# A change to a kernel

A Trainium2 kernel in Tile. Each change is traced through the code before it is run; then its result is given, and at the end why.

## The inputs

From the reference program:

~~~python
D_MODEL = 1024
BATCH = 1
SEQ = 512
DEPTH = 2
CHUNK = 64
HEAD_DIM = 64
N_HEADS_ATTN = 8
N_IDX_HEADS = 4
IDX_DIM = 64
TOPK_MAX = 256
Q_BLOCK = 64
N_HEADS_RET = 4
N_HEADS_MLSTM = 4
CONV_WIDTH = 4
ROPE_THETA = 10000.0
N_EXPERTS = 16
N_GROUPS = 4
EXPERTS_PER_GROUP = N_EXPERTS // N_GROUPS
TOP_K_EXPERTS = 2
D_FF_EXPERT = 256
LN_EPS = 1e-5
MIX_ATTN = N_HEADS_ATTN * HEAD_DIM
MIX_RET = N_HEADS_RET * HEAD_DIM
MIX_MLSTM = N_HEADS_MLSTM * HEAD_DIM
D_MIX = MIX_ATTN + MIX_RET + MIX_MLSTM
DEEPNORM_ALPHA = (2.0 * DEPTH) ** 0.25
DEEPNORM_BETA = (8.0 * DEPTH) ** -0.25
SPLIT_SIZES = (
    MIX_ATTN, MIX_ATTN, MIX_ATTN,
    N_IDX_HEADS * IDX_DIM, IDX_DIM, N_IDX_HEADS,
    MIX_RET, MIX_RET, MIX_RET, MIX_RET,
    MIX_MLSTM, MIX_MLSTM, MIX_MLSTM, MIX_MLSTM,
    N_HEADS_MLSTM, N_HEADS_MLSTM,
)
IN_PROJ_WIDTH = sum(SPLIT_SIZES)
SPLIT_OFFSETS = tuple(int(v) for v in np.cumsum((0,) + SPLIT_SIZES)[:-1])
SPLIT_POINTS = SPLIT_OFFSETS[1:]
GRID_W = 64
def setup_inputs(seed=0):
    out = dict(first_inputs(seed))
    for name, value in second_inputs(seed + 1).items():
        if name != "x":
            out[name + "_2"] = value
    return out
def setup_inputs(seed=0):
    import zlib
    import numpy as np
    out = dict(_drawn_inputs(seed))
    spreads = {}
    factors = {'i_bias': 64.0,
     'conv_b': 5.723,
     'ln_mix_g': 3.057,
     'ln_ffn_g': 3.157,
     'ln_ffn_b': 3.092,
     'norm_mix_w_2': 2.736,
     'norm_ffn_w_2': 2.711,
     'ab_sgu_norm_w_2': 7.111,
     'ab_sgu_b_2': 7.255,
     'ab_rel_bias_2': 7.294,
     'cd_decay_w_fwd_2': 3.802,
     'cd_decay_b_fwd_2': 8.0,
     'cd_decay_w_bwd_2': 3.22,
     'cd_decay_b_bwd_2': 8.0,
     'cd_head_norm_w_2': 8.0}
    for name, (base, spread) in spreads.items():
        noise = np.random.default_rng([zlib.crc32(name.encode()), seed]).standard_normal(out[name].shape)
        drawn = base * np.exp(spread * noise) if base else spread * noise
        out[name] = jnp.asarray(drawn.astype(out[name].dtype))
    for name, factor in factors.items():
        out[name] = (out[name] * factor).astype(out[name].dtype)
    return out
~~~

## The kernel

This version passes the check below. Parts that the changes do not touch are left out, as marked.

~~~python
import math
from contextlib import ExitStack, contextmanager
import numpy as np
import concourse.bass as bass
import concourse.tile as tile
from concourse import mybir
F32 = mybir.dt.float32
F32R = mybir.dt.float32r
I32 = mybir.dt.int32
AF = mybir.ActivationFunctionType
OP = mybir.AluOpType
AX = mybir.AxisListType
# ... lines 13 to 64 left out
    same = (p[:, None] // 64) == (p[None, :] // 64)
# ... lines 66 to 76 left out
class K:
    def __init__(s, ctx, tc, I):
        s.tc, s.nc, s.I, s.ctx = tc, tc.nc, I, ctx
        P = lambda name, bufs, **kw: ctx.enter_context(tc.tile_pool(name=name, bufs=bufs, **kw))
        s.con = P("con", 1)
        s.ring = P("ring", 2)
        s.big = P("big", 1)
        s.wk = P("wk", 2)
        s.mx = None
        s.pg = P("pg", 2, space=PSUM)
        s.pt = P("pt", 2, space=PSUM)
        s.ps = P("ps", 2, space=PSUM)
        s.po = P("po", 1, space=PSUM)
        s.pf = P("pf", 1, space=PSUM)
# ... lines 91 to 103 left out
    def phase(s, name, a=4, b=7, w=5):
        s.cnt = (a, b, w)
        with s.tc.tile_pool(name=name, bufs=1, reuse_waits="tile") as p:
            s.mx = p
            yield p
        s.mx = None
# ... lines 110 to 112 left out
    def t(s, pool, shape, dt, tag, bufs=None):
        kw = {} if bufs is None else {"bufs": bufs}
        return pool.tile(shape, dt, tag=tag, name=s.name(tag + "_"), **kw)
# ... lines 116 to 119 left out
    def W(s, *shape):
        return s.slot("W", 512, s.cnt[2], shape)
    def S5(s):
        return s.slot("S", 1280, 2, (1280,))
    def slot(s, tag, size, bufs, shape, dt=F32):
# ... lines 125 to 138 left out
    def later(s, n):
        p = s.tc.cur_priority
        s.tc.cur_priority = p + n
        yield
# ... lines 143 to 192 left out
    def gemm_tok(s, hT, w, tts, n, evac):
        per = min(512 // n, 2)
        groups = [tts[i:i + per] for i in range(0, len(tts), per)]
        ps = [s.t(s.pg, [128, 512], F32, "g")[:, :len(g) * n].rearrange("p (t n) -> p t n", n=n) for g in groups]
        s.blocks(hT, w, [(p[:, i], slice(tt * 128, tt * 128 + 128), i == 0, tt == g[-1]) for g, p in zip(groups, ps) for i, tt in enumerate(g)], True)
        for g, p in zip(groups, ps):
            evac(g[0], p)
    def gemm_first(s, hT, units, tts, halves=False):
        parts = []
        banks = [(s.pg, "g"), (s.pg, "g"), (s.pt, "t"), (s.pt, "t")]
# ... lines 203 to 215 left out
    def gemm_first_feat(s, hT, units, n):
        banks = [s.t(pool, [128, 512], F32, tag)[:, :n] for pool, tag in ((s.pg, "g"), (s.pg, "g"), (s.pt, "t"), (s.pt, "t"))]
# ... lines 218 to 224 left out
    def gemm_feat(s, hT, w, t0, n, evac):
        nf = w[0][0].shape[1] // 128
        ps = [s.t(s.pg, [128, 512], F32, "g")[:, :n] for _ in range(nf)]
        h = [x[:, :, t0:t0 + n] for x in hT]
        s.blocks(h, w, [(p, slice(f * 128, f * 128 + 128), True, True) for f, p in enumerate(ps)], False)
        for f, p in enumerate(ps):
# ... lines 231 to 236 left out
    def pt4(s, pool=None):
        pool = pool or s.ps
        tag = {id(s.pt): "t", id(s.ps): "s", id(s.po): "o", id(s.pf): "f"}[id(pool)]
        return s.t(pool, [128, 512], F32, tag).rearrange("p (a b) -> p a b", a=4)
    def rstd(s, out, var, eps, n):
        nc = s.nc
        ve = s.t(s.wk, [128, 16], F32, "ve", 2)
        nc.vector.tensor_scalar(ve[:, :n], var, eps, None, op0=OP.add)
        nc.gpsimd.tensor_tensor(out, ve[:, :n], s.mhalf[:, :n], op=OP.pow)
    def setup(s):
        nc, con, I = s.nc, s.con, s.I
# ... lines 248 to 257 left out
        with s.phase("setup"):
# ... lines 259 to 277 left out
    def setup_c(s, rows):
# ... lines 279 to 297 left out
        s.par = con.tile([128, 40], F32, name="par")
        nc.vector.tensor_copy(s.par, p[:, 2, 64:104])
# ... lines 300 to 306 left out
        mult = s.nc.vector.tensor_tensor
# ... lines 308 to 311 left out
    def affine(s, eng, tt, g, b, sl=slice(0, 1024)):
# ... lines 313 to 315 left out
    def setup_rope(s):
        nc, wk, con = s.nc, s.mx, s.b1
        invf = s.invf
        pi = s.t(wk, [128, 4], I32, "posi", 1)
        nc.sync.dma_start(pi, s.I["positions"][0].rearrange("(t p) -> p t", p=128))
        pf = s.t(wk, [128, 4], F32, "posf", 1)
        nc.vector.tensor_copy(pf, pi)
        mk = lambda: s.t(wk, [128, 4, 32], F32, "ang", 4)
        ang, nn, r = mk(), mk(), mk()
        nc.vector.tensor_tensor(ang, pf[:, :, None].to_broadcast([128, 4, 32]),
# ... lines 326 to 348 left out
        for comp, kind, rows, add in comps:
# ... lines 350 to 358 left out
    def ada_unit(s, key, w, cs, comp, rows, add, j, out):
# ... lines 360 to 366 left out
        p = s.t(s.pf, [128, 512], F32, "f")
# ... lines 368 to 371 left out
        part = s.t(s.wk, [128, 256], F32, "adap", 1)
# ... lines 373 to 376 left out
        for i, r in enumerate(rows):
            if out[i] is None:
                out[i] = s.t(s.wk, [128, 8], F32, "adaf", 2)
# ... lines 380 to 382 left out
            if j == 3 and len(m.shape) == 1:
                nc.tensor.transpose(q[:8, 128:256], out[i], s.ident)
                row = s.t(s.wk, [8, 128], F32, "adar", 1)
                nc.vector.tensor_copy(row, q[:8, 128:256])
                nc.sync.dma_start(m.rearrange("(d p) -> d p", p=128), row)
    def bcast(s, vec, tag, bufs=1):
# ... lines 389 to 397 left out
    def feat_half(s, hT, src, tt, h, scale=None, shift=None):
        s.feat(hT, [src[:, i * 128:i * 128 + 128] for i in range(4)], tt, 4 * h, scale, shift)
    def feat(s, hT, src, tt, d0, scale=None, shift=None):
# ... lines 401 to 437 left out
    def headnorm(s, x, eps=1e-5):
        nc = s.nc
        st = s.t(s.wk, [128, 3, 16], F32, "hn", 2)
# ... lines 441 to 449 left out
    def index_scores(s, iqT, ikT, iw):
# ... lines 451 to 454 left out
        for qt in range(1, 4):
            W = 128 * (qt + 1)
            c = sc[:, OFF[qt]:OFF[qt] + W]
            for h in range(4):
                b = (h % 2) * 64
                p = s.t(s.ps, [128, 512], F32, "s")
# ... lines 461 to 470 left out
    def topk_mask(s, sc):
        nc = s.nc
        for qt in range(1, 4):
            c = sc[:, OFF[qt]:OFF[qt] + 128 * (qt + 1)]
            m8 = s.t(s.wk, [128, 8], F32, "m8", 2)
# ... lines 476 to 481 left out
    def dsa(s, qT, kT, v, nm, out):
        nc = s.nc
        for qt in range(4):
            W = 128 * (qt + 1)
            po = s.t(s.po, [128, 512], F32, "o")
            st = s.t(s.wk, [128, 3, 8], F32, "dst", 2)
            def head(h):
                b = (h % 2) * 64
                p = s.t(s.pt, [128, 512], F32, "t")
# ... lines 491 to 495 left out
                yield from s.attend(W, e, st, h, [v[:, i, h * 64:h * 64 + 64] for i in range(qt + 1)], po)
            s.staggered(head(h) for h in range(8))
            out(qt, s.attend_end(po, st))
    def quad(s, h, qT, kT, v, dv, weight, y, st):
        nc = s.nc
        b = (h % 2) * 64
        for lt in range(4):
            n = 512 - 128 * lt
            p = s.t(s.ps, [128, 512], F32, "s")
# ... lines 505 to 507 left out
        py = s.t(s.ps, [128, 512], F32, "s")
# ... lines 509 to 537 left out
    def gates(s, l, ikw):
        nc = s.nc
        bi = s.t(s.wk, [128, 8], F32, "gbias", 1)
# ... lines 541 to 543 left out
        g = s.t(s.wk, [128, 4, 8], F32, "gpre", 1)
        nc.vector.tensor_tensor(g, ikw[:, :, 68:76], bi[:, None, :].to_broadcast([128, 4, 8]), op=OP.add)
        lf = s.t(s.wk, [128, 4, 4], F32, "glf", 1)
        ab = s.t(s.wk, [128, 4, 4], F32, "gab", 1)
# ... lines 548 to 576 left out
    def mlstm(s, qT, kT, v, mo, a, em, M, o):
        nc = s.nc
        y = s.B(4, 4, 65)
        for h in range(4):
            pm = s.t(s.ps, [128, 512], F32, "s")
# ... lines 582 to 595 left out
        dn = s.t(s.wk, [128, 4, 4], F32, "mden", 1)
        d2 = s.t(s.wk, [128, 4, 4], F32, "mden2", 1)
# ... lines 598 to 612 left out
    def b1_mixer(s, l):
        nc, I = s.nc, s.I
# ... lines 615 to 664 left out
        av = s.A(4, 512)
        for half in range(2):
            tokmajor(av[:, :, 256 * half:256 * half + 256], [(C_AV + 256 * half, 256)])
# ... lines 668 to 670 left out
        s.dsa(aT[0], aT[1], av, nm, lambda qt, oq: nc.gpsimd.dma_start(od[qt * 128:qt * 128 + 128, 0:512], oq))
# ... lines 672 to 712 left out
        for tt in range(4):
# ... lines 714 to 716 left out
        for tt in range(4):
# ... lines 718 to 725 left out
        for tt in range(4):
# ... lines 727 to 734 left out
        for tt in tts:
# ... lines 736 to 739 left out
    def normalize(s, t, act=False):
        nc = s.nc
        mv = s.t(s.wk, [128, 4], F32, "lnmv", 2)
        if act:
            d = s.W(512)
            sums = s.t(s.wk, [128, 4], F32, "lnsum", 2)
# ... lines 746 to 753 left out
        else:
            st = s.t(s.wk, [128, 2, 6], F32, "lnst", 2)
# ... lines 756 to 774 left out
    def route(s, scale, shift):
        nc, wk = s.nc, s.mx
        small = lambda tag, *sh: s.t(s.mx, [128] + list(sh), F32, tag, 1)
        wr = small("rwr", 8, 32)
# ... lines 779 to 784 left out
        pp = s.pt4(s.po)
        ps = s.t(s.ps, [128, 512], F32, "s")
        pss = ps[:, :64].rearrange("p (t e) -> p t e", t=4)
        for tt in range(4):
            ts = slice(tt * 128, tt * 128 + 128)
            for half in range(2):
                p = s.transposes([s.x[tt][:, half * 512 + i * 128:half * 512 + i * 128 + 128] for i in range(4)], (s.ps, s.pt)[half])
                s.scaled(h[tt][:, 4 * half:4 * half + 4], p, 4 * half, scale, shift)
        for tt in range(4):
# ... lines 794 to 839 left out
        for tt in range(4):
            tt_(cum[:, tt + 1], cum[:, tt], es[:, tt], op=OP.add)
        pp = s.t(s.ps, [128, 512], F32, "s")
# ... lines 843 to 845 left out
        slot = small("rslot", 4, 16)
# ... lines 847 to 853 left out
        t2 = small("rt2", 2, 4, 16)
        idxf = small("ridxf", 2, 4)
        tt_(t2, kv, slot[:, None].to_broadcast([128, 2, 4, 16]), op=OP.mult)
        nc.vector.tensor_reduce(idxf.rearrange("p k t -> p (k t)"), t2.rearrange("p k t e -> p (k t) e"), axis=AX.X, op=OP.add)
        load = small("rload", 1)
        loadi = s.t(wk, [128, 1], I32, "rloadi", 1)
        gate = small("rgate", 2, 4)
        src = s.t(s.mx, [128, 2, 4], I32, "rsrc", 1)
        def rest():
            nc.vector.tensor_reduce(load, pp[:, 64:80], axis=AX.X, op=OP.max)
            nc.vector.tensor_copy(loadi, load)
            tt_(t2, kv, sc[:, None].to_broadcast([128, 2, 4, 16]), op=OP.mult)
            nc.vector.tensor_reduce(gate.rearrange("p k t -> p (k t)"), t2.rearrange("p k t e -> p (k t) e"), axis=AX.X, op=OP.add)
# ... lines 867 to 884 left out
        for tt in range(4):
# ... lines 886 to 907 left out
    def expert(s, l, e, yg, gf):
        nc, I = s.nc, s.I
        hh, hl = s.hT
        js = slice((e % 4) * 128, (e % 4) * 128 + 128)
        p = s.t(s.ps, [128, 512], F32, "s")
# ... lines 913 to 920 left out
        pt = s.transposes([hid[:, i * 128:i * 128 + 128] for i in range(2)], s.po)
        dh = s.t(s.mx, [128, 2, 128], F32R, "eh", 2)
        dl = s.t(s.mx, [128, 2, 128], F32R, "el", 2)
        nc.scalar.copy(dh, pt)
        nc.vector.tensor_sub(dl, pt, dh.bitcast(F32))
        w = s.wunit([I["w_down"][l][e].rearrange("(k p) n -> p k n", p=128)], 2, 1024)
        y = s.t(s.mx, [128, 1024], F32, "y", 2)
        for half in range(2):
            p = s.t(s.pt, [128, 512], F32, "t")
# ... lines 930 to 961 left out
        for tt in range(4):
# ... lines 963 to 973 left out
        for tt in range(4):
# ... lines 975 to 1006 left out
        for tt in range(4):
# ... lines 1008 to 1011 left out
        for tt in range(4):
# ... lines 1013 to 1016 left out
    def norm_scale(s, i, ffn, row):
        x = s.con.tile([128, 8], F32, name=s.name("nsc"))
        c = 16 * ffn + 8 * i
        s.nc.vector.tensor_tensor(x, s.mod[("b", i), 4 if ffn else 1, row], s.par[:, c:c + 8], op=OP.mult)
        return x
    def rms_rows(s, ss, n, cols):
        nc = s.nc
        nc.vector.tensor_scalar(ss, ss, 1.0 / cols, None, op0=OP.mult)
        s.rstd(ss, ss, 1e-6, n)
    def rms_tile(s, xt):
        nc = s.nc
        ss = s.t(s.wk, [128, 1], F32, "rmss", 2)
        y = s.B(1024)
        nc.scalar.activation(y, xt, AF.Square, accum_out=ss)
        s.rms_rows(ss, 1, 1024)
        nc.scalar.mul(y, xt, ss)
# ... lines 1033 to 1036 left out
        for tt in range(len(xs) if isinstance(xs, list) else xs.shape[0] // 128):
            if isinstance(xs, list):
                x = xs[tt]
            else:
                x = s.B(1024)
                s.nc.sync.dma_start(x, xs[tt * 128:tt * 128 + 128])
            y = s.rms_tile(x)
            for h in range(2):
                s.feat_half(hT, y[:, 512 * h:512 * h + 512], tt, h, sc, sh)
    def load_rows(s, dram, nt):
        xs = []
        for tt in range(nt):
            x = s.B(1024)
            s.nc.sync.dma_start(x, dram[tt * 128:tt * 128 + 128])
            xs.append(x)
        return xs
    def add_out(s, xs, gate, dram):
        nc = s.nc
        def evac(tt, sl, p):
            t = s.W(512)[:, :sl.stop - sl.start]
            nc.vector.tensor_tensor(t, p, gate[:, sl], op=OP.mult)
            nc.vector.tensor_tensor(xs[tt][:, sl], xs[tt][:, sl], t, op=OP.add)
            if sl.stop == 1024 and dram is not None:
                nc.sync.dma_start(dram[tt * 128:tt * 128 + 128], xs[tt])
        return evac
    def sgu(s, oT, u, v, nt):
        nc, I = s.nc, s.I
        ss = s.t(s.wk, [128, 4], F32, "sguss", 1)
        for tt in range(nt):
            q = s.W(512)
            nc.scalar.activation(q, v[:, tt], AF.Square, accum_out=ss[:, tt:tt + 1])
        s.rms_rows(ss[:, :nt], nt, 512)
        for tt in range(nt):
            nc.vector.scalar_tensor_tensor(v[:, tt], v[:, tt], ss[:, tt:tt + 1], s.sgunw, op0=OP.mult, op1=OP.mult)
            p = s.t(s.ps, [128, 512], F32, "s")
            for g in range(4):
                nc.tensor.matmul(p[:, g * 128:g * 128 + 128], s.sguT[:, g, :], v[:, tt, g * 128:g * 128 + 128], start=True, stop=True)
            a = s.W(512)
            for g in range(4):
                gs = slice(g * 128, g * 128 + 128)
                nc.vector.scalar_tensor_tensor(a[:, gs], p[:, gs], s.par[:, 36 + g:37 + g], u[:, tt, gs], op0=OP.add, op1=OP.mult)
            s.feat_half(oT, a, tt, 0)
    def ab_setup(s):
        nc, I = s.nc, s.I
        s.sgunw = s.t(s.mx, [128, 512], F32, "sgunw", 1)
        nc.sync.dma_start(s.sgunw, rows128(I["ab_sgu_norm_w_2"][0]))
        raw = s.W(4, 128)
        nc.sync.dma_start(raw, I["ab_sgu_w_2"][0].rearrange("g p q -> p g q"))
        s.sguT = s.t(s.mx, [128, 4, 128], F32, "sguT", 1)
        nc.scalar.copy(s.sguT, s.transposes([raw[:, g, :] for g in range(4)]))
    def ab_proj(s, hT, nt):
        nc = s.nc
        w = s.I["ab_w_in_2"][0]
        n = nt * 128
        tts = range(nt)
        u = s.A(4, 512)
        v = s.A(4, 512)
        def gelu(i):
            return lambda t0, p: nc.scalar.activation((u, v)[i // 2][:, t0:t0 + 2, (i % 2) * 256:(i % 2) * 256 + 256], p, AF.Gelu_apprx_tanh)
        s.gemm_first(hT, [(s.wcols(w, [(256 * i, 256)]), 256, gelu(i)) for i in range(2)], tts)
        for i in (2, 3):
            s.gemm_tok(hT, s.wcols(w, [(256 * i, 256)]), tts, 256, gelu(i))
        qT = s.A(4, 512)
        kT = s.A(4, 512)
        def qdst(a, p):
            if nt == 2:
                return a, p
            return a.rearrange("p (t r c) -> p r t c", t=4, r=8), p.rearrange("p (r t c) -> p r t c", t=4, r=8)
        for i in range(4):
            wu = s.wcols(w, [(1024 + 256 * i, 256)])
            if i < 2:
                s.gemm_feat(hT, wu, 0, n, lambda f, p: nc.scalar.mul(*qdst(qT[:, 2 * i + f, :n], p), -0.125))
            else:
                s.gemm_feat(hT, wu, 0, n, lambda f, p: nc.scalar.copy(kT[:, 2 * i - 4 + f, :n], p))
        va = s.A(4, 512)
        for i in range(2):
            wu = s.wcols(w, [(2048 + 256 * i, 256)])
            s.gemm_tok(hT, wu, tts, 256, lambda t0, p: nc.scalar.copy(va[:, t0:t0 + 2, 256 * i:256 * i + 256], p))
        return u, v, qT, kT, va
    @staticmethod
# ... lines 1117 to 1123 stand in the diff
        nc.scalar.activation(e[:, :W], e[:, :W], AF.Exp, bias=st[:, 0, h:h + 1], scale=-1.0, accum_out=st[:, 2, h:h + 1])
        yield
        nb = W // 128
        pp = s.transposes([e[:, i * 128:i * 128 + 128] for i in range(nb)], s.pt)
        et = s.V(4, 128)
        (nc.scalar.copy if h % 2 else nc.vector.tensor_copy)(et[:, :nb, :], pp)
        yield
        for i in range(nb):
            nc.tensor.matmul(po[:, h * 64:h * 64 + 64], et[:, i, :], vs[i], start=i == 0, stop=i == nb - 1)
    def attend_end(s, po, st):
        nc = s.nc
        nc.vector.reciprocal(st[:, 1, :], st[:, 2, :])
        oq = s.V(512)
        nc.vector.tensor_tensor(oq.rearrange("p (h d) -> p h d", h=8), po.rearrange("p (h d) -> p h d", h=8),
                                st[:, 1, :, None].to_broadcast([128, 8, 64]), op=OP.mult)
        return oq
    def ab_ctx(s, ctx, ctx_out):
        nc = s.nc
        s.ab_setup()
        s.zero256 = s.t(s.mx, [128, 256], F32, "zero256", 1)
        nc.vector.memset(s.zero256, 0.0)
        hT = s.new_hT()
        s.rms_feat(hT, ctx, 0, 0, 1)
        u, v, qT, kT, va = s.ab_proj(hT, 2)
        nc.sync.dma_start(s.kc, kT[:, :, 0:256])
        nc.sync.dma_start(s.vc, va[:, 0:2, :])
        oT = s.new_hT()
        s.sgu(oT, u, v, 2)
        for qt in range(2):
            po = s.t(s.po, [128, 512], F32, "o")
            st = s.t(s.wk, [128, 3, 8], F32, "dst", 2)
            def head(h):
                b = (h % 2) * 64
                p = s.t(s.ps, [128, 512], F32, "s")
                nc.tensor.matmul(p[:, :256], qT[b:b + 64, h // 2, qt * 128:qt * 128 + 128], kT[b:b + 64, h // 2, 0:256],
                                 start=True, stop=True)
                e = s.V(512)
                nc.vector.tensor_tensor_reduce(e[:, :256], p[:, :256], s.zero256, op0=OP.add, op1=OP.min, scale=1.0,
                                               scalar=3.0e38, accum_out=st[:, 0, h:h + 1])
                yield from s.attend(256, e, st, h, [va[:, i, h * 64:h * 64 + 64] for i in range(2)], po)
            s.staggered(head(h) for h in range(8))
            s.feat_half(oT, s.attend_end(po, st), qt, 1)
        g = s.bcastB(s.mod[("b", 0), 2, 1])
        xs = s.load_rows(ctx, 2)
        s.out_proj(oT, s.I["ab_w_out_2"][0], range(2), s.add_out(xs, g, ctx_out))
    def ab_layer(s):
        nc, I = s.nc, s.I
        s.ab_setup()
        hT = s.new_hT()
        g, b = s.bcastB(I["ln_ffn_g"][1]), s.bcastB(I["ln_ffn_b"][1])
        for tt in range(4):
            s.affine(nc.vector, tt, g, b)
        s.rms_feat(hT, s.x, 0, 0, 0)
        u, v, qT, kT, va = s.ab_proj(hT, 4)
        vd = s.dr.tile([T, 512], F32, name="vd")
        nc.sync.dma_start(vd.rearrange("(t p) c -> p t c", p=128), va)
        kc = s.B(4, 256)
        vc = s.B(2, 512)
        nc.sync.dma_start(kc, s.kc)
        nc.sync.dma_start(vc, s.vc)
        oT = s.new_hT()
        s.sgu(oT, u, v, 4)
        grid = lambda a: a.rearrange("p (r c) -> p r c", c=64)
        hh, hl = oT
        for ct in range(4):
            c0 = 16 * ct
            k0 = (0, 8, 24, 32)[ct]
            bias = s.t(s.mx, [128, 9, 256], F32, "bias", 1)
            nc.sync.dma_start(bias[:, 0:8, :], I["c_relbias"][(0, 1, 1, 2)[ct]])
            nc.vector.memset(bias[:, 8, :], 0.0)
            mk = s.t(s.mx, [128, 256], F32, "namask", 1)
            nc.sync.dma_start(mk, I["c_namask"][ct])
            nc.gpsimd.tensor_tensor(bias[:, 0:8, :], mk[:, None, :].to_broadcast([128, 8, 256]), bias[:, 0:8, :], op=OP.subtract)
            vw = s.t(s.mx, [128, 2, 512], F32, "vw", 2)
            for i in range(2):
                for r in range(4):
                    t0 = (4 * i + r) * 64 + k0
                    nc.sync.dma_start(vw[32 * r:32 * r + 32, i, :], vd[t0:t0 + 32, :])
            po = s.t(s.po, [128, 512], F32, "o")
            st = s.t(s.wk, [128, 3, 8], F32, "dst", 2)
            def head(h):
                b = (h % 2) * 64
                p = s.t(s.ps, [128, 512], F32, "s")
# ... lines 1207 to 1215 left out
                yield from s.attend(512, e, st, h, [vw[:, 0, hs], vw[:, 1, hs], vc[:, 0, hs], vc[:, 1, hs]], po)
            s.staggered(head(h) for h in range(8))
            oq = s.attend_end(po, st)
            pt = s.transposes([oq[:, i * 128:i * 128 + 128] for i in range(4)])
            cols = lambda a: a.rearrange("p k (r c) -> p k r c", c=64)[:, 4:8, :, c0:c0 + 16]
            src = pt.rearrange("p k (r c) -> p k r c", c=16)
# ... lines 1222 to 1227 left out
        nc, I = s.nc, s.I
# ... lines 1229 to 1273 left out
    def decays(s, al, nt, chunk, d):
        nc, I = s.nc, s.I
# ... lines 1276 to 1278 left out
        p = s.pt4(s.pt)
        for tt in range(nt):
# ... lines 1281 to 1285 left out
        for hp in range(2):
            z = s.t(s.ps, [128, 512], F32, "s")
            nc.tensor.matmul(z[:, :n], dw[:, hp * 128:hp * 128 + 128], aT[:16, :n], start=True, stop=True)
            zb = s.W(512)[:, :n]
            nc.vector.tensor_scalar(zb, z[:, :n], s.par[:, 32 + 2 * d + hp:33 + 2 * d + hp], None, op0=OP.add)
# ... lines 1291 to 1321 left out
    def cd_states(s, al, kT, v):
        nc = s.nc
        s0 = s.t(s.mx, [128, 2, 2, 128], F32, "s0", 1)
        for d in range(2):
# ... lines 1326 to 1336 left out
            p = s.t(s.ps, [128, 512], F32, "s")
# ... lines 1338 to 1347 left out
        for tt in range(4):
# ... lines 1349 to 1358 left out
    def cd_layer(s, ctx):
        nc, I = s.nc, s.I
# ... lines 1361 to 1371 left out
        al = s.t(s.mx, [128, 4, 32], F32, "al", 1)
        def first(tt, p):
            nc.scalar.copy(al[:, tt], p[:, 0, 256:])
            nc.scalar.copy(r0[:, tt], p[:, 0, :256])
        qkT = []
        for i in range(2):
            r0 = s.B(4, 256)
            if i == 0:
                s.gemm_first(hT, [(s.wcols(w, [(512, 256), (2048, 32)]), 288, first)], range(4))
            else:
                s.gemm_tok(hT, s.wcols(w, [(768, 256)]), range(4), 256, lambda t0, p: nc.scalar.copy(r0[:, t0:t0 + 2], p))
            r1 = s.B(4, 256)
            s.axial(r1, r0)
            qk = s.B(2, 512)
            s.tok_to_feat(qk, r1, 2, 0.125 if i == 0 else None)
            qkT.append(qk)
        qT, kT = qkT
        v = s.A(4, 512)
        for i in range(2):
            wu = s.wcols(w, [(1024 + 256 * i, 256)])
            s.gemm_tok(hT, wu, range(4), 256, lambda t0, p: nc.scalar.copy(v[:, t0:t0 + 2, 256 * i:256 * i + 256], p))
        s0 = s.cd_states(*cs)
        ch = lambda a: a.rearrange("p h (c l) -> p h c l", l=64)
        QE, KE, KD, DEC = [], [], [], []
        for d in range(2):
            la, b = s.decays(al, 4, True, d)
            dk = s.t(s.mx, [128, 2, 8], F32, "dk", 2)
            last = ch(b)[:, :, :, 63]
            nc.scalar.activation(dk, last, AF.Exp)
            rem = la if d == 0 else s.B(2, 512)
            for hp in range(2):
                nc.vector.tensor_tensor(ch(rem)[:, hp], last[:, hp, :, None].to_broadcast([128, 8, 64]), ch(b)[:, hp], op=OP.subtract)
            if d == 0:
                run, qe = b, s.B(2, 512)
            else:
                nc.vector.tensor_tensor(b, b, la, op=OP.subtract)
                nc.vector.tensor_tensor(la, rem, la, op=OP.add)
                run, qe, rem = la, rem, b
            nc.scalar.activation(qe, run, AF.Exp)
            nc.vector.tensor_tensor(qe, qe, qT, op=OP.mult)
            ke = run
            nc.scalar.activation(ke, run, AF.Exp, scale=-1.0)
            nc.vector.tensor_tensor(ke, ke, kT, op=OP.mult)
            nc.scalar.activation(rem, rem, AF.Exp)
            nc.vector.tensor_tensor(rem, rem, kT, op=OP.mult)
            kt = s.B(4, 256)
            s.to_tokens(kt, rem, 4)
            QE.append(qe)
            KE.append(ke)
            KD.append(kt)
            DEC.append(dk)
        ST = []
        for d in range(2):
            S = s.A(8, 256)
            order = list(range(8)) if d == 0 else list(range(7, -1, -1))
            nc.vector.tensor_copy(S[:, order[0]], s0[:, d].rearrange("p a b -> p (a b)"))
            for j in range(7):
                n, m = order[j], order[j + 1]
                r = (n % 2) * 64
                p = s.t(s.ps, [128, 512], F32, "s")
                for h in range(4):
                    nc.tensor.matmul(p[(h % 2) * 64:(h % 2) * 64 + 64, (h // 2) * 128:(h // 2) * 128 + 128],
                                     KD[d][r:r + 64, n // 2, h * 64:h * 64 + 64], v[r:r + 64, n // 2, h * 128:h * 128 + 128],
                                     start=True, stop=True)
                for hp in range(2):
                    hs = slice(hp * 128, hp * 128 + 128)
                    nc.vector.scalar_tensor_tensor(S[:, m, hs], S[:, n, hs], DEC[d][:, hp, n:n + 1], p[:, hs], op0=OP.mult, op1=OP.add)
            ST.append(S)
        gw = s.t(s.mx, [128, 128], F32, "hnw", 1)
        nc.sync.dma_start(gw, rows128(I["cd_head_norm_w_2"][0]))
        G = s.A(4, 512)
        for i in range(2):
            wu = s.wcols(w, [(1536 + 256 * i, 256)])
            s.gemm_tok(hT, wu, range(4), 256, lambda t0, p: nc.scalar.activation(G[:, t0:t0 + 2, 256 * i:256 * i + 256], p, AF.Silu))
        for tt in range(4):
            gv = G[:, tt].rearrange("p (h d) -> p h d", h=4)
            nc.gpsimd.tensor_tensor(gv, gv, gw[:, None, :].to_broadcast([128, 4, 128]), op=OP.mult)
        fT = s.A(4, 512)
        for i in range(2):
            wu = s.wcols(w, [(256 * i, 256)])
# ... lines 1452 to 1461 stand in the diff
                pv = p.rearrange("p (d a l) -> p d a l", d=2, a=2)
                for d in range(2):
                    for a in range(2):
# ... lines 1465 to 1480 stand in the diff
                    nc.tensor.matmul(out, at[:, h, :], v[:, tt, h * 128:h * 128 + 128], start=True, stop=False)
                    for c in range(2):
                        n = 2 * tt + c
                        for d in range(2):
# ... lines 1485 to 1507 stand in the diff
            p = s.t(s.pg, [128, 512], F32, "g")
            s.mm3(p, [((yh[:, tt, 128 * j:128 * j + 128], yl[:, tt, 128 * j:128 * j + 128]), ft[j][tt])
                      for j in range(2) for tt in range(4)])
            nc.scalar.copy(hh[:, g], p)
            nc.vector.tensor_sub(hl[:, g], p, hh[:, g].bitcast(F32))
        gm = s.bcastB(s.mod[("b", 1), 2, 0])
        s.out_proj(oT, I["cd_w_out_2"][0], range(4), s.add_out(s.x, gm, None))
    def run(s, out):
        nc, I = s.nc, s.I
        with s.tc.tile_pool(name="b1", bufs=1, reuse_waits="tile") as s.b1:
            s.setup()
            ctx = s.dr.tile([256, D], F32, name="ctxd")
            for l in range(2):
                with s.phase(f"mix{l}", a=4, b=5, w=3):
                    s.b1_mix_layer(l)
                with s.phase(f"moe{l}", w=2):
                    s.b1_moe_layer(l)
        with s.phase("abc", a=5, b=4):
            s.ab_ctx(I["ctx_2"][0], ctx)
        s.dump("b2_ctxm0", ctx)
        with s.phase("fc", b=4, w=4):
            s.ffn(0, ctx, 2, 1)
        s.dump("b2_ctx1", ctx)
        with s.phase("ab", a=5, b=3, w=3):
            s.ab_layer()
        s.dump("b2_xm0", None)
# ... lines 1534 to 1540 stand in the diff
            s.ffn(1, None, 4, 0, out)
    def ada_all(s, i):
        I = s.I
        if i < 2:
            s.ada(i, I["w_ada"][i], s.cs[0],
                  [(0, "feat", (0,), 0.0), (1, "feat", (0,), 1.0), (2, "row", (0,), 1.0), (3, "feat", (0,), 0.0),
                   (4, "feat", (0,), 1.0), (5, "row", (0,), 1.0)])
        else:
            j = i - 2
            both = (0, 1) if j == 0 else (0,)
            s.ada(("b", j), I["ada_w_2"][j], s.cs[1],
                  [(0, "feat", (0, 1), 0.0), (1, "feat", (0, 1), 1.0), (2, "row", both, 0.0), (3, "feat", both, 0.0),
                   (4, "feat", both, 1.0), (5, "row", both, 0.0)])
_INS = ['x', 'c', 'positions', 'w_ada', 'b_ada', 'w_in', 'i_bias', 'f_bias', 'conv_w', 'conv_b', 'w_out', 'ln_mix_g',
        'ln_mix_b', 'w_router', 'b_router', 'w_gate', 'w_up', 'w_down', 'ln_ffn_g', 'ln_ffn_b', 'c_2', 'ctx_2', 'c_ctx_2',
        'ada_w_2', 'ada_b_2', 'norm_mix_w_2', 'norm_ffn_w_2', 'ffn_w_gate_2', 'ffn_w_up_2', 'ffn_w_down_2', 'ab_w_in_2',
        'ab_w_out_2', 'ab_sgu_norm_w_2', 'ab_sgu_w_2', 'ab_sgu_b_2', 'cd_w_in_2', 'cd_w_out_2',
        'cd_decay_w_fwd_2', 'cd_decay_b_fwd_2', 'cd_decay_w_bwd_2', 'cd_decay_b_bwd_2', 'cd_head_norm_w_2', 'final_norm_w_2']
ROWS = ['c', 'c_2', 'c_ctx_2', 'b_ada', 'ada_b_2', 'ln_mix_g', 'ln_mix_b', 'ln_ffn_g', 'ln_ffn_b', 'norm_mix_w_2', 'norm_ffn_w_2',
        'cd_decay_b_fwd_2', 'cd_decay_b_bwd_2', 'ab_sgu_b_2']
def arrays_of(inputs):
    a = {n: np.ascontiguousarray(inputs[n]) for n in _INS}
    for n, v in constants().items():
        a["c_" + n] = np.ascontiguousarray(v)
    a["c_rows"] = np.concatenate([np.asarray(inputs[n]).reshape(-1, 128) for n in ROWS])
    rb = np.asarray(inputs['ab_rel_bias_2'])[0]
    q, k = np.arange(128), np.arange(256)
    row = (k[None, :] // 32) - (q[:, None] // 16) + 7
    a["c_relbias"] = np.ascontiguousarray(np.stack([
        rb[:, row, np.clip((k[None, :] % 32) - (q[:, None] % 16) + off + 15, 0, 30)].transpose(1, 0, 2) for off in (0, -8, -16)]))
    return a
def kernel(**inputs):
    import concourse.bacc as bacc
    from concourse.bass_utils import run_bass_kernel_spmd
    arrays = {"in_" + n: v for n, v in arrays_of(inputs).items()}
    nc = bacc.Bacc("TRN2", target_bir_lowering=False, num_devices=1)
    I = {n[3:]: nc.dram_tensor(n, v.shape, mybir.dt.from_np(v.dtype), kind="ExternalInput").ap() for n, v in arrays.items()}
    out = nc.dram_tensor("out_0_dram", (1, T, D), F32, kind="ExternalOutput").ap()
    with tile.TileContext(nc) as tc:
        with ExitStack() as ctx:
            K(ctx, tc, I).run(out[0])
    r = run_bass_kernel_spmd(nc, [arrays], core_ids=[0])
    return r.results[0]["out_0_dram"].reshape(1, T, D)
~~~

## The check

Each version is built for the chip and then run in the instruction-level simulator with its race detector on. The run must end, and the outputs must be finite and agree with the reference within bounds. A version can fail by a data race, a semaphore race, a deadlock, NaN or inf, wrong values, a read of memory that it has not written, or a refusal by the build. The simulator fills memory that was never written with NaN and refuses most reads of bytes that still belong to an earlier tile. Tile gives a tile its slot at its first write; tiles of one tag take their slots in the order in which the code first writes them, while other ready work may be reordered; a deadlock over slots is found when the kernel is built.

## Change 1, to the kernel above

~~~diff
--- before.py
+++ after.py
@@ -1117,7 +1117,7 @@
     def staggered(gens):
         live = []
         for g in list(gens) + [None, None, None]:
-            live = ([g] if g else []) + live
+            live += [g] if g else []
             live = [x for x in live if next(x, 0) is None]
     def attend(s, W, e, st, h, vs, po):
         nc = s.nc
@@ -1452,10 +1452,10 @@
             s.gemm_feat(hT, wu, 0, 512, lambda f, p: nc.scalar.copy(fT[:, 2 * i + f, :], p))
         oT = s.new_hT()
         hh, hl = oT
-        for tt in range(4):
+        par = lambda x: x.rearrange("p (a b) l -> p b a l", b=2)
+        def tile(tt):
             ts = slice(tt * 128, tt * 128 + 128)
-            at = s.W(4, 128)
-            av = at.rearrange("p (a b) l -> p b a l", b=2)
+            at = s.t(s.mx, [128, 4, 128], F32, "at", 2)
             for b in range(2):
                 rs = slice(64 * b, 64 * b + 64)
                 p = s.t(s.ps, [128, 512], F32, "s")
@@ -1465,16 +1465,14 @@
                         nc.tensor.matmul(pv[:, d, a], KE[d][rs, a, ts], QE[d][rs, a, ts], start=True, stop=True)
                 m = lambda d: s.glamask[:, d, None, :].to_broadcast([128, 2, 128])
                 t2 = s.W(2, 128)
-                nc.vector.tensor_tensor(av[:, b], pv[:, 0], m(0), op=OP.mult)
+                nc.vector.tensor_tensor(par(at)[:, b], pv[:, 0], m(0), op=OP.mult)
                 nc.vector.tensor_tensor(t2, pv[:, 1], m(1), op=OP.mult)
-                nc.vector.tensor_tensor(av[:, b], av[:, b], t2, op=OP.add)
-            q = s.W(4, 128)
-            o = s.W(4, 128)
-            ss = s.t(s.wk, [128, 4], F32, "glass", 2)
+                nc.vector.tensor_tensor(par(at)[:, b], par(at)[:, b], t2, op=OP.add)
+            yield
             po = []
             for b in range(2):
                 rs = slice(64 * b, 64 * b + 64)
-                p = s.t(s.ps, [128, 512], F32, "s")
+                p = s.t(s.pt, [128, 512], F32, "t")
                 for a in range(2):
                     h = 2 * a + b
                     out = p[:, a * 128:a * 128 + 128]
@@ -1485,23 +1483,27 @@
                             nc.tensor.matmul(out[c * 64:c * 64 + 64], QE[d][rs, a, n * 64:n * 64 + 64],
                                              ST[d][rs, n, a * 128:a * 128 + 128], start=False, stop=d == 1)
                 po.append(p[:, 0:256].rearrange("p (a l) -> p a l", a=2))
-            par = lambda x: x.rearrange("p (a b) l -> p b a l", b=2)
+            q = s.W(4, 128)
+            ss = s.t(s.wk, [128, 4], F32, "glass", 2)
             for b in range(2):
                 nc.scalar.activation(par(q)[:, b], po[b], AF.Square)
             nc.vector.tensor_reduce(ss, q, axis=AX.X, op=OP.add)
             s.rms_rows(ss, 4, 128)
+            yield
+            o = s.W(4, 128)
             sv = ss.rearrange("p (a b) -> p b a", b=2)
             for b in range(2):
                 nc.vector.tensor_tensor(par(o)[:, b], po[b], sv[:, b, :, None].to_broadcast([128, 2, 128]), op=OP.mult)
             of = o.rearrange("p h d -> p (h d)")
             nc.vector.tensor_tensor(of, of, G[:, tt], op=OP.mult)
             s.feat_half(oT, of, tt, 1)
+        s.staggered(tile(tt) for tt in range(4))
         ft = [s.wunit([I["c_f512"][j].rearrange("(k p) n -> p k n", p=128)], 4, 512) for j in range(2)]
         for g in range(4):
             yh = s.B(4, 256, dt=F32R)
             yl = s.B(4, 256, dt=F32R)
             for tt in range(4):
-                p = s.t(s.ps, [128, 512], F32, "s")
+                p = s.t(*(((s.po, [128, 512], F32, "o"), (s.pf, [128, 512], F32, "f"))[tt % 2]))
                 nc.tensor.matmul(p[:, :256], fT[:, g, tt * 128:tt * 128 + 128], s.f128, start=True, stop=True)
                 nc.scalar.copy(yh[:, tt], p[:, :256])
                 nc.vector.tensor_sub(yl[:, tt], p[:, :256], yh[:, tt].bitcast(F32))
@@ -1534,7 +1536,7 @@
         with s.phase("f0", b=2, w=4):
             s.ffn(0, None, 4, 0)
         s.dump("b2_x1", None)
-        with s.phase("cd", a=5, b=8):
+        with s.phase("cd", a=5, b=8, w=3):
             s.cd_layer(ctx)
         s.dump("b2_xm1", None)
         with s.phase("f1", b=2, w=4):
~~~

### Trace

1. The hunks, in order.
 - `staggered`: `live = [g] + live` becomes `live += [g]`, so each round runs the oldest generator first. It touches `dsa`, `ab_ctx`, `ab_layer` and now `cd_layer` (PSUM tags "t", "s", "o"; the `V` slots).
 - `cd_layer` head: the loop body becomes the generator `tile(tt)`. `at` leaves the W slots for `s.mx` tag "at", 2 buffers, [128,4,128] F32. `par` moves up and replaces `av`.
 - Score part: `par(at)[:, b]` replaces `av[:, b]`, then a `yield`. The output `p` moves from `s.ps` "s" to `s.pt` "t".
 - Tail: `q` and `ss` are taken later, a `yield` follows `rms_rows`, and `o` is taken after it. `s.staggered(tile(tt) for tt in range(4))` drives it.
 - Transform part: `p` moves from "s" to "o" or "f" by `tt % 2`.
 - `run`: phase "cd" gets `w=3` in place of the default 5.

2. Does the new loop still finish every generator? `tile` has two yields, so three segments S1, S2, S3. The list is four generators and three None, seven rounds.
 - Round 0: S1(0).
 - Round 1: S2(0), S1(1).
 - Round 2: S3(0), S2(1), S1(2).
 - Round 3: S3(1), S2(2), S1(3).
 - Round 4: S3(2), S2(3).
 - Round 5: S3(3).
 - Round 6: nothing.
 A bare yield returns None and keeps the generator; an ended one returns 0 and is dropped. `live += [g] if g else []` parses as `live += ([g] if g else [])`. For `head` in `ab_ctx`, head 7 starts in round 7 and ends in round 9 of 0 to 10. All work is emitted before `attend_end`.

3. Can oldest-first starve a slot in the attention heads? In `ab_ctx`, round k issues the `po` matmuls of head k-2 (reading `et`), then the transposes and `et` of head k-1 (reading its `e`), then `p` and `e` of head k. When `et`(k-1) is taken, `et`(k-2) has had its last read and `e`(k-1) has been transposed. When `e`(k) is taken, `e`(k-1) has been transposed, so only `et`(k-1) is live beside it. That needs two V slots. Newest-first held `e`(k), `et`(k-2) and `et`(k-1), so demand falls. The transposed tile `pp` in "t" is drained by the copy inside its own segment.
 `dsa` also puts its scores in "t". Lines 491 to 495 are left out. Even if a yield held one score bank, the older head's `pp` would take the second slot and free it in the same segment.

4. Do the heads still accumulate correctly in `po`? `start=i == 0, stop=i == nb - 1` runs entirely inside one segment, so no other head's matmul falls inside a group in the bank. The Trainium skill's PSUM page says a `first_mm` clears the bits of the whole bank on the quadrants written, not the data. A finished head's 64 columns therefore keep their sums. Columns h*64 are disjoint, and so are the `st[:, 2, h:h + 1]` columns.

5. Two "t" slots in `cd_layer`: S2(tt) takes both, for b=0 and b=1, and `po` holds them over the yield. Is "t" asked for before they are free?
 - Round 1: S2(0) takes both; S1(1) uses only "s".
 - Round 2: S3(0) reads `po[0]` and `po[1]` in the two `par(o)` multiplies, then calls `feat_half`. S2(1) takes both again, after those reads.
 - Round 3 repeats this for tiles 1 and 2; round 5 reads tile 3.
 Newest-first would have put S2(1) ahead of S3(0) and blocked; the flipped `staggered` avoids that. The body of `feat` is left out, but if it transposes into "t", its request follows both reads. If it uses "s", the earlier S1 score banks are drained by the multiplies of S1. Either way no cycle appears.

6. Lifetime of the other carried tiles.
 - `at`: written in S1(k), last read in S2(k) in round k+1, ahead of S1(k+1). Two buffers cover it.
 - `ss`, tag "glass", 2 buffers: written in S2(k), last read in S3(k), which precedes S2(k+1).
 - W slots: `t2` (twice), `q` and `o` each begin and end inside one segment. `q` is consumed by `tensor_reduce` before the yield. None crosses a yield, so three slots suffice here. The old body kept `at`, `q` and `o` there together.

7. Does `w=3` strangle the rest of `cd_layer`? `add_out` uses one W tile per call. `decays` takes `zb` per `hp`, but lines 1291 to 1321 are left out, as is `axial`. Phases "mix" and "ab" run with three W slots, though neither visibly calls `decays`. This is a real unseen place; the printed lines give no set of four live W tiles.

8. Space: "at" adds 2 × 4·128·4 = 4096 bytes per partition. W is 512 floats, 2048 bytes per slot, so two fewer slots return 4096. The net change in the pool is zero. PSUM stays at 2+2+2+1+1 = 8 banks, since tags "o" and "f" already exist.

9. Are the views right? `par` maps "p (a b) l -> p b a l" on [128,4,128], so `par(at)[:, b]` is [128,2,128] with head 2a+b at (b, a). That matches `h = 2 * a + b` in `at[:, h, :]`. Every element of `at` is written for b=0 and b=1 before S2, and both halves of `q` before the reduce. `at` in SBUF is legal for the Vector writes and as the stationary operand. `def tile` shadows the module name inside `cd_layer` only; no printed line there uses the module.

10. Accumulation in the "t" bank: for a=0 the `start=True` matmul fills 128 columns and the `start=False` matmuls add. Then a=1 starts, clearing bits but not the finished a=0 data. The sequence per bank is as before and no yield splits it. S1(k) writes different banks, under "s".

11. Transform part: `s.t(*(...)[tt % 2])` unpacks pool, shape, dtype and tag in the order of `t`. Trips: tt=0 "o", 1 "f", 2 "o", 3 "f". Each is written over columns 0 to 255 by one matmul, read by the scalar copy and the subtract, then dead. tt=2 waits for tt=0's reads, which precede it. The following `p` in "g" is untouched. No printed line in this loop holds "f" or "o" otherwise, and `ada_unit` runs as a call outside it.

12. Weighing: no fault is found. The riskiest new access is S2(tt+1) writing both "t" banks while the preceding `po` may be unread. It is closed by `live += [g] if g else []`, which emits S3(tt) first. What remains is a possible slot deadlock from `w=3` in unseen helpers. The forecast is that the version will pass.

Verdict before the run: it passes the check (chance of passing: 85 in 100).

### Result

The version passed the check.

## Why change 1 passed

A near version deadlocked:

~~~text
DeadlockException: Deadlock detected!
Tile t_7427_36667 (needed by I-36668, InstMatmult from kernel.py::1479) is waiting for a slot of tag 't' of pool 'pt' (bufs=2); all of that tag's slots are held by t_7417_36617, t_7418_36628.
Tile g_7514_37163 (needed by I-37165, InstMatmult from kernel.py::181) is waiting for a slot of tag 'g' of pool 'pg' (bufs=2); all of that tag's slots are held by g_7502_37041, g_7503_37042.
Tile wh_7524_37281 (needed by I-37283, InstTensorCopy from kernel.py::158) is waiting for a slot of tag 'wh' of pool 'ring' (bufs=4); all of that tag's slots are held by wh_7500_37037, wh_7509_37153, wh_7512_37159, wh_7521_37275.
[cut]
~~~

From that version to this one:

~~~diff
--- before.py
+++ after.py
@@ -1118,5 +1118,5 @@
         live = []
         for g in list(gens) + [None, None, None]:
-            live = ([g] if g else []) + live
+            live += [g] if g else []
             live = [x for x in live if next(x, 0) is None]
     def attend(s, W, e, st, h, vs, po):
~~~

The tightest place is `pt`, tag "t", with 2 slots. Each `tile(tt)` takes both for `po[0]` and `po[1]` and carries them over the second `yield`; only the `par(o)` multiplies of the last segment finish reading them. The code's own order decides: tiles of one tag get slots in written order, and `q` and `o` share the W slots, so the multiplies that free a pair, which first write `o`, must not stand behind the next tile's `q`, which reads the next pair.

`live += [g] if g else []` gives that order. Round 2 runs the last segment of tile 0, then the middle segment of tile 1, then the first of tile 2.

The near version differs only in `live = ([g] if g else []) + live`. Its round 2 asks for tile 1's pair before tile 0's final reads. The message fits: `t_7427_36667`, needed by an `InstMatmult`, waits while `t_7417_36617` and `t_7418_36628` hold both slots. That these are tile 0's pair is likely; the message does not name the tile index. The waits on "g" and "wh" are likely work queued behind it. The build stopped, so nothing reached a chip.

The old `cd_layer` had a plain loop and took this pair from "s", so the newest-first order never met it.

The trace in hindsight. The forecast was right. Step 5 decided it: it ran rounds 1, 2, 3 and 5 and said that newest-first "would have put S2(1) ahead of S3(0) and blocked", which the near version's deadlock bears out.

Step 6 has a side error: "The old body kept `at`, `q` and `o` there together." A slot is taken at first write. `q` is first written from `po`, after the matmuls that last read `at`, and `o` after `tensor_reduce` has read `q`. So the three were never necessarily live at once.

Step 7 rested on left-out lines in `decays` and `axial`; the pass settles that `w=3` builds. Steps 3 and 5 also left parts of `dsa` and `feat` unseen; the pass settles their slot demand.

To carry over. When a loop body becomes a generator that carries every slot of a tag over a yield, write out one middle round and check that the driver issues the last reads of the old tiles before the next request for that tag.
